# A change to a kernel

A Trainium2 kernel in raw Bass. Each change is traced through the code before it is run; then its result is given, and at the end why.

## The inputs

From the reference program:

~~~python
D_MODEL = 1024
BATCH = 1
SEQ = 256
DEPTH = 1
HEAD_DIM = 64
DA_HEADS = 4
DA_QK = DA_HEADS * 2 * HEAD_DIM
DA_V = DA_HEADS * 2 * HEAD_DIM
NA_HEADS = 8
NA_W = NA_HEADS * HEAD_DIM
GRID_W = 64
NA_ROWS = 8
NA_COLS = 16
Q_BLOCK = 128
D_FF = int(math.ceil(8 * D_MODEL / 3 / 256) * 256)
IN_COLS = 2 * DA_QK + DA_V + 3 * NA_W + 2 * D_MODEL
EPS = 1e-6
NEG = -1e30
MLA_HEADS = 8
MLA_NOPE_DIM = 64
MLA_ROPE_DIM = 32
MLA_QK_DIM = MLA_NOPE_DIM + MLA_ROPE_DIM
MLA_V_DIM = 64
MLA_WIDTH = MLA_HEADS * MLA_V_DIM
MLA_Q_RANK = 384
MLA_KV_RANK = 256
ROPE_THETA = 10000.0
GLA_HEADS = 4
GLA_DV = D_MODEL // 2
GLA_DK = GLA_DV // 2
GLA_HEAD_K = GLA_DK // GLA_HEADS
GLA_HEAD_V = GLA_DV // GLA_HEADS
GLA_GATE_RANK = 16
GLA_GATE_TAU = 16.0
GLA_CHUNK = 64
D_FF_2 = -(-8 * D_MODEL // (3 * 256)) * 256
NORM_EPS = 1e-6
IN_SIZES = (MLA_Q_RANK, MLA_KV_RANK, MLA_ROPE_DIM,
            GLA_DK, GLA_DK, GLA_DV, GLA_GATE_RANK, GLA_DV,
            D_MODEL, D_MODEL)
def setup_inputs(seed=0):
    out = dict(first_inputs(seed))
    for name, value in second_inputs(seed + 1).items():
        if name != "x":
            out[name + "_2"] = value
    return out
def setup_inputs(seed=0):
    import zlib
    import numpy as np
    out = dict(_drawn_inputs(seed))
    spreads = {}
    factors = {'subln_w': 3.056,
     'rpb': 2.714,
     'post_mix_w': 2.982,
     'pre_ffn_w': 3.124,
     'post_ffn_w': 4.538,
     'ln_mix_2': 6.456,
     'mla_norm_cq_2': 8.0,
     'mla_norm_ckv_2': 8.0,
     'gla_b_gate_2': 6.942,
     'gla_norm_2': 8.0,
     'ln_ffn_2': 16.566,
     'final_norm_2': 8.075}
    for name, (base, spread) in spreads.items():
        noise = np.random.default_rng([zlib.crc32(name.encode()), seed]).standard_normal(out[name].shape)
        drawn = base * np.exp(spread * noise) if base else spread * noise
        out[name] = __import__('jax').numpy.asarray(drawn.astype(out[name].dtype))
    for name, factor in factors.items():
        out[name] = (out[name] * factor).astype(out[name].dtype)
    return out
~~~

## The kernel

This version passes the check below. Parts that the changes do not touch are left out, as marked.

~~~python
import math
from contextlib import ExitStack
import concourse.bass as bass
from concourse import mybir
F32 = mybir.dt.float32
F32R = mybir.dt.float32r
I32 = mybir.dt.int32
U32 = mybir.dt.uint32
ALU = mybir.AluOpType
ACT = mybir.ActivationFunctionType
AX = mybir.AxisListType
P = 128
SEQ = 256
TOKS = SEQ // P
D = 1024
KD = D // P
D_FF = 2816
KF = D_FF // P
EPS = 1e-6
FAR = 1e30
BIG = 3e38
DA_HEADS, NA_HEADS, HD = 4, 8, 64
GRID, NA_ROWS, NA_COLS = 64, 8, 16
RPB_ROW, RPB_HEAD = 2 * NA_COLS - 1, (2 * NA_ROWS - 1) * (2 * NA_COLS - 1)
MLA_H, NOPE, ROPE, MLA_QK, MLA_V = 8, 64, 32, 96, 64
Q_RANK, KV_RANK = 384, 256
GLA_H, GLA_DK, GLA_DV, GLA_CHUNK = 4, 64, 128, 64
LEVELS = (32, 16, 8, 4, 2, 1)
RING = 9
LAG = 3
SUPER = [
    ("qk_a", ("w_in",), KD, ((0, 0, 512, 0), (0, 512, 512, 512))),
    ("v_a_q_b", ("w_in",), KD, ((0, 1024, 512, 0), (0, 1536, 512, 512))),
    ("k_b_v_b", ("w_in",), KD, ((0, 2048, 512, 0), (0, 2560, 512, 512))),
    ("gate_a", ("w_in",), KD, ((0, 3072, 512, 0), (0, 3584, 512, 512))),
# ... lines 36 to 57 left out
SC = {s[0]: s for s in SUPER}
FIRST, UNITS = {}, []
# ... lines 60 to 62 left out
def timeline(last=None):
    out = []
    def do(*step):
        return ("do",) + step
    def mm(name, group, tasks=(), lead=0, every=1):
        n = SC[name][2]
        items = [("mm", name, t, kt) for g in range(0, n, group) for t in range(TOKS)
                 for kt in range(g, min(g + group, n))]
        left = list(tasks)
        for i, it in enumerate(items):
            out.append(it)
            if it[3] == n - 1:
                out.append(("take", name, it[2]))
            if left and i >= lead and (i - lead) % every == 0:
                out.extend(left.pop(0))
        for rest in left:
            out.extend(rest)
    def whole(name, t, inside=None, behind=6):
        for kt in range(SC[name][2]):
            out.append(("mm", name, t, kt))
            if inside and kt == behind:
                out.append(inside)
        out.append(("take", name, t))
    def ffn(up, down, tag, nxt):
        whole(f"{up}0", 0, do("norm_turn", tag, 1), 6)
        whole(f"{up}0", 1, do("ffn_turn", f"{up}0", 0), 4)
        for j in range(1, 5):
            name = f"{up}{j}"
            mm(name, 4, [[do("ffn_turn", f"{up}{j - 1}", 1)], [do("ffn_turn", name, 0)]], 4, 11)
        whole(f"{up}5", 0, do("ffn_turn", f"{up}4", 1), 4)
        whole(f"{up}5", 1, do("ffn_turn", f"{up}5", 0), 6)
        tail = KF - KD
        for g in range(0, tail, 4):
            for t in range(TOKS):
                for kt in range(g, min(g + 4, tail)):
                    out.append(("mm", down, t, kt))
                    if (t, kt) == (0, 3):
                        out.append(do("ffn_turn", f"{up}5", 1))
        for t in range(TOKS):
            for kt in range(tail, KF):
                out.append(("mm", down, t, kt))
                if nxt and (t, kt) == (1, KF - 2):
                    out.append(do("norm_turn", nxt, 0))
            if nxt and t == 1:
                out.append(("ahead", FIRST[down] + KF + 5))
            out.append(("take", down, t))
    out.append(do("first_norm", 0))
    out.append(("ahead", 1))
    out.append(do("norm_turn", "mix", 0))
    out.append(do("first_norm", 1))
    whole("qk_a", 0, do("norm_turn", "mix", 1), 3)
    whole("qk_a", 1, do("setup"), 1)
    mm("v_a_q_b", 2, [[do("qk_a_turn", 0)], [do("qk_a_turn", 1)]], 1, 4)
    q = [[] for _ in range(24)]
    q[0].append(do("q_b_turn", 0))
    q[1].append(do("q_b_turn", 1))
    q[9].append(do("k_b_turn", 0))
    q[10].append(do("k_b_turn", 1))
    for i in range(8):
        q[i].append(do("score", "da", i))
        q[i + 1].append(do("combine", i))
        q[i + 2].append(do("turn_p", "da", i))
        q[i + 3].append(do("pv", "da", i))
        if i % 4 == 3:
            q[i + 4].append(do("da_norm", i // 4))
            q[i + 5].append(do("da_heads", i // 4))
            q[i + 6].append(do("turn_y", "da", i // 4))
    for i in range(8):
        q[10 + i].append(do("score", "na", i))
        q[12 + i].append(do("turn_p", "na", i))
        q[13 + i].append(do("pv", "na", i))
        if i % 4 == 3:
            q[14 + i].append(do("head_norm", "na", i // 4))
            q[15 + i].append(do("turn_y", "na", i // 4))
    FIRST_OF = ("da_norm", "head_norm", "score", "pv", "turn_p", "combine", "da_heads", "turn_y")
    order = lambda slot: sorted(slot, key=lambda st: FIRST_OF.index(st[1]) if st[1] in FIRST_OF else -1)
    q = [order(slot) for slot in q]
    mm("k_b_v_b", 1, q[0:8], 1, 2)
    mm("gate_a", 1, q[8:16], 1, 2)
    mm("gate_b", 1, q[16:24], 1, 2)
    mm("branch_a", 4)
    whole("branch_b", 0)
    whole("branch_b", 1, do("norm_turn", "merged", 0), 2)
    whole("out", 0, do("norm_turn", "merged", 1), 3)
    whole("out", 1, do("norm_turn", "ffn", 0), 6)
    ffn("up", "down", "ffn", None if last == 1 else "mix2")
    if last == 1:
        return out
    whole("latent", 0, do("norm_turn", "mix2", 1), 6)
    whole("latent", 1)
    mm("gla_qkv", 4, [[do("latent_turn", 0)], [do("latent_turn", 1)]], 4, 4)
    mm("gla_og", 4, [[do("gla_qk_turn", 0)], [do("gla_qk_turn", 1)]], 4, 4)
    g = [[] for _ in range(13)]
    g[0] = [do("gate_lr_turn", 0)]
# ... lines 157 to 165 left out
    g[12].append(do("gla_state"))
    mm("gate_a2", 1, g[0:8], 1, 2)
    mm("uq", 1, g[8:11], 1, 2)
    mm("ukv", 1, g[11:13], 1, 2)
    m = [[] for _ in range(16)]
    m[0] = [do("gla_output", 0), do("gla_output", 1)]
# ... lines 172 to 181 left out
    m = m[0:3] + [order(slot) for slot in m[3:]]
    mm("gate_b2", 1, m[0:8], 1, 2)
    mm("gla_o", 1, m[8:16], 0, 1)
    whole("mla_o", 0)
    whole("mla_o", 1, do("norm_turn", "merged2", 0), 2)
    whole("out2", 0, do("norm_turn", "merged2", 1), 3)
    whole("out2", 1, do("norm_turn", "ffn2", 0), 6)
    ffn("up2", "down2", "ffn2", None)
    return out
def program(nc, known, last, ins, out):
# ... lines 192 to 194 left out
    with ctx:
        def tick(name, key=None, by=1):
            if name not in sems:
                sems[name] = ctx.enter_context(nc.semaphore(name))
            counts[name] = counts.get(name, 0) + by
            marks[name, key] = counts[name]
            return sems[name], by
        def at(name, key=None):
            if name not in sems:
                sems[name] = ctx.enter_context(nc.semaphore(name))
            return sems[name], known.get((name, key), 1) if known else 1
        def last_of(name):
            return sems[name], counts[name]
        def sb(name, shape, dtype=F32, scope=ctx):
            return scope.enter_context(nc.sbuf_tensor(name, shape, dtype))
        hi = sb("weights_high", [P, RING, 1024], F32R)
        with ExitStack() as s:
            raw = sb("weights_raw", [P, RING, 1024], F32, s)
        lo = sb("weights_low", [P, RING, 1024], F32R)
        row = sb("row", [P, TOKS, D])
        hT = [sb("h_high", [P, KD, SEQ], F32R), sb("h_low", [P, KD, SEQ], F32R)]
        yT = [sb("y_high", [P, KD, SEQ], F32R), sb("y_low", [P, KD, SEQ], F32R)]
        gain = sb("gain", [P, 2, D])
        ident = sb("ident", [P, P])
        stats = sb("stats", [P, 256])
        half = sb("minus_half", [P, 4])
        lam = sb("lambda", [P, 4])
        pos_i = sb("positions", [P, TOKS], I32)
        pos_f = sb("positions_f", [P, TOKS])
        inv = sb("inverse_period", [P, 16])
# ... lines 225 to 230 left out
        after = sb("sum_after", [P, P])
        lmask = sb("level_mask", [P, 7, GLA_CHUNK])
        def sb1(name, shape, dtype=F32):
            return sb(name, shape, dtype, att1)
        with ExitStack() as att1:
# ... lines 236 to 244 left out
            gates1 = sb1("gates_1", [P, 2, TOKS, D])
            lam_in = sb1("lambda_in", [P, 4, HD])
            sub_w = sb1("subln_bc", [P, P])
            dist = sb1("distance", [P, TOKS, SEQ])
            nbias = sb1("minus_bias", [P, NA_HEADS, 6, GRID])
        x = sb("x", [P, TOKS, D])
        with ExitStack() as s:
# ... lines 252 to 259 left out
            ED = sb("level_decay", [P, 512], F32, s)
            QE = sb("level_q", [P, 2, SEQ], F32, s)
            gz, KE = QE, gl
            AC = sb("gla_attn_parts", [P, 2, 4, GLA_CHUNK], F32, s)
            AT = sb("gla_attn_T", [P, TOKS, 2, 2, 2, GLA_CHUNK], F32, s)
            dchunk = sb("chunk_decay", [P, 2, 4], F32, s)
            ST = sb("gla_states", [P, 3, 2, GLA_DV], F32, s)
# ... lines 267 to 291 left out
        acc = ctx.enter_context(nc.psum_tensor("acc", [P, 4, 512], F32))
        aux = [ctx.enter_context(nc.psum_tensor(f"aux{i}", [P, 512], F32)) for i in range(4)]
        def acc_of(t):
            return acc[:, 2 * t:2 * t + 2, :]
        free_col = [0]
        cols = {}
        def stat(key, n=1):
            if key not in cols:
                cols[key] = free_col[0]
                free_col[0] += n
                assert free_col[0] <= 256
            return stats[:, cols[key]:cols[key] + n]
        def operand(name, kt):
            if name in ("branch_a", "mla_o"):
                return yT, kt
            if name in ("branch_b", "gla_o"):
                return yT, 4 + kt
            if name == "uq":
                return yT, kt
            if name == "ukv":
                return yT, 3 + kt
            if name in ("down", "down2"):
                return (yT, kt) if kt < KD else (fT, kt - KD)
            return hT, kt
        OPERAND_READY = {"qk_a": "mix", "branch_a": "y_da", "branch_b": "y_na", "out": "merged", "up0": "ffn",
# ... lines 317 to 319 left out
        for st in steps:
            used_before.append(n_used)
            if st[0] == "mm" and st[2] == TOKS - 1:
                n_used += 1
        n_units = n_used
        def ahead_of(i):
            _, name, _, kt = steps[i]
            return max(used_before[i] + RING - LAG, FIRST[name] + kt + 2)
        names = [s_[0] for s_ in SUPER if FIRST[s_[0]] < n_units]
        def slot_free(u):
            name, kt = UNITS[u]
            return ("mm_done", (name, TOKS - 1)) if kt == SC[name][2] - 1 else ("weights_used", u)
        def unit_width(name):
            return sum(p_[2] for p_ in SC[name][3])
        def att_q(kind, hb, i):
            qt, n = divmod(i, 4)
            s_ = slice(qt * P, qt * P + P)
            if kind == "mla":
                return qmT[:, 2 * n + hb, s_]
            return (qaT if kind == "da" else qbT)[:, hb, n, s_]
        def att_k(kind, hb, i):
            qt, n = divmod(i, 4)
            if kind == "mla":
                return kmT[:, 2 * n + hb, 0:(qt + 1) * P]
            return (kaT if kind == "da" else kbT)[:, n, :]
        def att_keys(kind, i):
            return (i // 4 + 1) * P if kind == "mla" else SEQ
        probs = {"da": T1, "na": T1, "mla": T2}
        probs_T = {"da": PT1, "na": PT1, "mla": PT2}
        block = ctx.enter_context(nc.Block())
        @block.sync
        def _(sp):
            dram = ins
            def load_x(t):
                sp.dma_start(x[:, t, :], dram["x"][0, t * P:(t + 1) * P, :]).then_inc(*tick(f"x_loaded{t}", None, 16))
            def bc(ap, n=P):
                return ap.to_broadcast([n, ap.shape[-1]]) if ap.shape[0] == 1 else ap
            def load_small(dst, src, key):
                sp.dma_start(dst, src).then_inc(*tick("small_loaded", key, 16))
            def weights(u):
                name, kt = UNITS[u]
                slot = u % RING
                if u >= RING:
                    sp.wait_ge(*at(*slot_free(u - RING)))
                for m, c, w, d in SC[name][3]:
                    src = dram[SC[name][1][m]][0, kt * P:(kt + 1) * P, c:c + w]
                    sp.dma_start(raw[:, slot, d:d + w], src).then_inc(*tick(f"raw_loaded{slot}", u, 16))
            load_x(0)
            sp.dma_start(gain[:, 0, :], bc(dram["pre_mix_w"])).then_inc(*tick("gain0", "mix", 16))
            weights(0)
            load_x(1)
            for u in range(1, RING):
                weights(u)
            sp.dma_start(gain[:, 1, :], bc(dram["post_mix_w"])).then_inc(*tick("gain1", "out", 16))
            for n, name in enumerate(("lambda_q1", "lambda_k1", "lambda_q2", "lambda_k2")):
                load_small(lam_in[:, n, :], bc(dram[name]), name)
            load_small(sub_w[:, :], bc(dram["subln_w"]), "subln_w")
            for t in range(TOKS):
                load_small(pos_i[:, t:t + 1], dram["positions_2"][:, t * P:(t + 1) * P].rearrange("a p -> p a"),
                           "positions")
            flat = gates1.rearrange("p g t d -> p (g t d)")
            for r in range(2):
                for h in range(NA_HEADS):
                    src = bass.AP(tensor=dram["rpb"].tensor,
                                  offset=h * RPB_HEAD + (5 - r) * RPB_ROW + NA_COLS - 1 - (GRID - 1),
                                  ap=[[1, GRID], [RPB_ROW, 6], [1, GRID]])
                    dst = flat[r * GRID:(r + 1) * GRID, h * 6 * GRID:(h + 1) * 6 * GRID]
                    sp.dma_start(dst.rearrange("p (t j) -> p t j", t=6), src)\
                        .then_inc(*tick("bias_loaded", (r, h), 16))
            for u in range(RING, n_units):
                weights(u)
                if u == FIRST["gate_b"] + 4:
                    sp.wait_ge(*at("scored", ("da", 7)))
                    for t in range(TOKS):
                        sp.dma_start(x[:, t, :], dram["x"][0, t * P:(t + 1) * P, :])\
                            .then_inc(*tick("x_again", None, 16))
                if u == FIRST["up0"] + 4 and last != 1:
                    sp.wait_ge(*at("merged", ("merged", 1)))
                    for key, dst, src in (("cq", cq_w, bc(dram["mla_norm_cq_2"])),
                                          ("ckv", ckv_w, bc(dram["mla_norm_ckv_2"])),
                                          ("gln", gln_w, bc(dram["gla_norm_2"])),
                                          ("gb", gb_w, bc(dram["gla_b_gate_2"])),
                                          ("gate2", wg2, dram["gla_w_gate2_2"][0])):
                        sp.dma_start(dst[:, :], src).then_inc(*tick("small2_loaded", None, 16))
                if u == 20:
                    sp.wait_ge(*at("pool", "bias_masked"))
                    for g in range(2):
                        for t in range(TOKS):
                            sp.dma_start(gates1[:, g, t, :], bc(dram["b_gate"][:, g * D:(g + 1) * D]))\
                                .then_inc(*tick("gate_bias", None, 16))
            for t in range(TOKS):
                if last == 1:
                    sp.wait_ge(*at("residual", ("down", t)))
                    src = x[:, t, :]
                else:
                    sp.wait_ge(*at("normed", ("final", t)))
                    src = row[:, t, :]
                sp.dma_start(out[0, t * P:(t + 1) * P, :], src).then_inc(*tick("stored", t, 16))
            sp.wait_ge(*at("stored", TOKS - 1))
        @block.scalar
        def _(act):
            split = [0]
            def advance(n):
                while split[0] < min(n, n_units):
                    u = split[0]
                    w = unit_width(UNITS[u][0])
                    act.wait_ge(*at(f"raw_loaded{u % RING}", u))
                    nc.scalar.activation(hi[:, u % RING, 0:w], raw[:, u % RING, 0:w], ACT.Copy)\
                        .then_inc(*tick("high_ready", u))
                    split[0] += 1
            def turned_high(key, bank, n, dst, kt0, t, scale=1.0):
                act.wait_ge(*at("turned", key))
                nc.scalar.activation(dst[0][:, kt0:kt0 + n, t * P:(t + 1) * P],
                                     aux[bank][:, 0:n * P].rearrange("p (k s) -> p k s", k=n), ACT.Copy,
                                     scale=scale).then_inc(*tick("turned_high", key))
            def sum_squares(src, junk, key):
                nc.scalar.activation(junk, src, ACT.Square, accum_out=stat(("ss", key))).then_inc(
                    *tick("sumsq", key))
            def pre_norm(tag, t):
                sum_squares(x[:, t, :], row[:, t, :], (tag, t))
            def take(name, t):
                a0, a1 = acc[:, 2 * t, :], acc[:, 2 * t + 1, :]
                if name not in ("branch_a", "branch_b", "gla_o", "mla_o", "out2", "down2"):
                    act.wait_ge(*at("mm_done", (name, t)))
                if name == "qk_a":
                    nc.scalar.activation(row[:, t, :].rearrange("p (b c) -> p b c", b=2), acc_of(t), ACT.Copy)\
                        .then_inc(*tick("acc_act", (name, t)))
                elif name in ("v_a_q_b", "k_b_v_b"):
                    act.wait_ge(*at("turned", ("qk_a", t, 1) if name == "v_a_q_b" else ("q_b", t)))
                    nc.scalar.activation(row[:, t, 0:512], a1 if name == "v_a_q_b" else a0, ACT.Copy)\
                        .then_inc(*tick("acc_act", (name, t)))
                elif name in ("gate_a", "gate_b"):
# ... lines 452 to 491 left out
            def step(kind, *a):
                if kind == "first_norm":
                    act.wait_ge(*at(f"x_loaded{a[0]}"))
                    pre_norm("mix", a[0])
                elif kind == "setup":
                    act.wait_ge(*at("vec", "sin_args"))
                    nc.scalar.activation(sin[:, :, :], sin[:, :, :], ACT.Sin)
# ... lines 499 to 503 left out
                elif kind == "norm_turn":
# ... lines 505 to 508 left out
                    if t == TOKS - 1:
                        for n, table in enumerate((GAIN0, GAIN1)):
                            if tag in table:
                                key, src = table[tag]
                                src = ins[src]
                                src = src if len(src.shape) == 2 else src.rearrange("(a n) -> a n", a=1)
                                act.dma_start(gain[:, n, :], src.to_broadcast([P, D]))\
                                    .then_inc(*tick(f"gain{n}", key, 16))
                elif kind == "qk_a_turn":
                    t, = a
                    act.wait_ge(*at("turned", ("qk_a", t, 1)))
                    nc.scalar.activation(kaT[:, :, t * P:(t + 1) * P],
                                         aux[2 * t + 1][:, :].rearrange("p (k s) -> p k s", k=4), ACT.Copy)\
                        .then_inc(*tick("turned_out", ("k_a", t)))
                elif kind == "q_b_turn":
                    t, = a
                    act.wait_ge(*at("turned", ("q_b", t)))
                    for hb in range(2):
                        s = slice(hb * HD, hb * HD + HD)
                        i = nc.scalar.activation(qbT[s, hb, :, t * P:(t + 1) * P],
                                                 aux[2][s, :].rearrange("p (k s) -> p k s", k=4),
                                                 ACT.Copy, scale=-HD ** -0.5)
                    i.then_inc(*tick("turned_out", ("q_b", t)))
                elif kind == "k_b_turn":
# ... lines 533 to 537 left out
                elif kind == "score":
                    kind, i = a
                    n = att_keys(kind, i)
                    T = probs[kind]
                    act.wait_ge(*at("logits", (kind, i)))
                    for hb in range(2):
                        j = nc.scalar.activation(T[:, i % 2, hb * 256:hb * 256 + n], T[:, i % 2, hb * 256:hb * 256 + n],
                                                 ACT.Exp, scale=-1.0, bias=stat(("min", kind, i), 2)[:, hb:hb + 1],
                                                 accum_out=stat(("sum", kind, i // 4), 8)[
                                                     :, 2 * (i % 4) + hb:2 * (i % 4) + hb + 1])
                        j.then_inc(*tick("probs", (kind, i)))
# ... lines 549 to 640 left out
        def _(pe):
            reader = {}
            acc_reader = {}
            def operand_key(tag, t):
                if tag.startswith("y_"):
                    return ("y", tag[2:], t)
                return (tag, t, 1)
            def into(bank):
                if bank in reader:
                    pe.wait_ge(*at(*reader[bank]))
            def turn(key, bank, tiles, read):
                into(bank)
                for n, src in enumerate(tiles):
                    w = src.shape[-1]
                    i = nc.tensor.transpose(aux[bank][0:w, n * P:(n + 1) * P], src, ident[:, :])
                i.then_inc(*tick("turned", key))
                reader[bank] = read
            def slices(ap, n):
                return [ap[:, k * P:(k + 1) * P] for k in range(n)]
            ACC_READ = {"qk_a": ("acc_act",), "v_a_q_b": ("acc_act", "acc_vec"), "k_b_v_b": ("acc_act", "acc_vec"),
# ... lines 661 to 690 left out
            def step(kind, *a):
                if kind == "norm_turn":
                    tag, t = a
                    src = ("merged", (tag, t)) if tag.startswith("merged") else ("normed", (tag, t))
                    pe.wait_ge(*at(*src))
                    for b in range(2):
                        turn((tag, t, b), 2 * t + b, slices(row[:, t, 512 * b:512 * b + 512], 4),
                             ("turned_low", (tag, t, b)))
                elif kind == "qk_a_turn":
                    t, = a
                    pe.wait_ge(*at("acc_act", ("qk_a", t)))
                    for b, r in ((0, ("vec", ("q_a", t))), (1, ("turned_out", ("k_a", t)))):
                        turn(("qk_a", t, b), 2 * t + b, slices(row[:, t, 512 * b:512 * b + 512], 4), r)
                elif kind in ("q_b_turn", "k_b_turn"):
                    t, = a
                    pe.wait_ge(*at("acc_act", ("v_a_q_b" if kind == "q_b_turn" else "k_b_v_b", t)))
                    turn((kind[:3], t), 2, slices(row[:, t, 0:512], 4), ("turned_out", (kind[:3], t)))
                elif kind == "score":
# ... lines 709 to 725 left out
                elif kind == "turn_p":
                    kind, i = a
                    T = probs[kind]
# ... lines 729 to 878 left out
        def _(dve):
            split = [0]
            def advance(n):
                while split[0] < min(n, n_units):
                    u = split[0]
                    w = unit_width(UNITS[u][0])
                    dve.wait_ge(*at("high_ready", u))
                    nc.vector.tensor_tensor(lo[:, u % RING, 0:w], raw[:, u % RING, 0:w],
                                            hi[:, u % RING, 0:w].bitcast(F32), ALU.subtract)\
                        .then_inc(*tick("low_ready", u))
                    split[0] += 1
            def then(i):
                i.then_inc(*tick("vec_chain"))
                dve.wait_ge(*last_of("vec_chain"))
            def signal(i, name, key, wait=False):
                i.then_inc(*tick(name, key))
                if wait:
                    dve.wait_ge(*last_of(name))
            def turned_low(key, bank, n, dst, kt0, t, scale=1.0):
                dve.wait_ge(*at("turned_high", key))
                s = slice(t * P, (t + 1) * P)
                nc.vector.scalar_tensor_tensor(dst[1][:, kt0:kt0 + n, s],
                                               aux[bank][:, 0:n * P].rearrange("p (k s) -> p k s", k=n), scale,
                                               dst[0][:, kt0:kt0 + n, s].bitcast(F32), ALU.mult, ALU.subtract)\
                    .then_inc(*tick("turned_low", key))
            def normed(tag, t, g):
                dve.wait_ge(*at("rstd", (tag, t)))
                dve.wait_ge(*at(f"gain{g}", tag))
                nc.vector.scalar_tensor_tensor(row[:, t, :], x[:, t, :], stat(("rstd", (tag, t))), gain[:, g, :],
                                               ALU.mult, ALU.mult).then_inc(*tick("normed", (tag, t)))
            def bcast(ap, n):
                return ap.rearrange("p (k o) -> p k o", o=1).to_broadcast([P, ap.shape[1], n])
            def take(name, t):
# ... lines 912 to 939 left out
                elif name in ("out", "down"):
                    dve.wait_ge(*at("rstd", ("post_" + name, t)))
                    dve.wait_ge(*at("gain1", name))
                    signal(nc.vector.scalar_tensor_tensor(two(row[:, t, :]), acc_of(t),
                                                          stat(("rstd", ("post_" + name, t))), two(gain[:, 1, :]),
# ... lines 945 to 981 left out
                elif name == "uq":
# ... lines 983 to 987 left out
                    A = rt[:, 0, :, :, :].rearrange("p h a d -> p h (a d)")
                    B = rt[:, 1, :, :, :].rearrange("p h a d -> p h (a d)")
# ... lines 990 to 1006 left out
            def step(kind, *a):
# ... lines 1008 to 1016 left out
                elif kind == "qk_a_turn":
                    t, = a
                    dve.wait_ge(*at("turned", ("qk_a", t, 0)))
                    for c in range(2):
                        s = slice(c * HD, c * HD + HD)
                        i = nc.vector.tensor_tensor(
                            qaT[s, c, :, t * P:(t + 1) * P], aux[2 * t][s, :].rearrange("p (k s) -> p k s", k=4),
                            stat("q_scale", 4)[s, :].rearrange("p (k o) -> p k o", o=1).to_broadcast([HD, 4, P]),
                            ALU.mult)
                    signal(i, "vec", ("q_a", t))
                elif kind == "score":
                    kind, i = a
                    qt, n = divmod(i, 4)
                    T = probs[kind]
# ... lines 1031 to 1040 left out
                    for hb in range(2):
# ... lines 1042 to 1048 left out
                        nc.vector.tensor_tensor_reduce(
                            out=T[:, i % 2, hb * 256:hb * 256 + keys], in0=aux[i % 2][:, hb * 256:hb * 256 + keys],
                            in1=add, scale=scale, scalar=BIG, op0=ALU.add, op1=ALU.min,
                            accum_out=stat(("min", kind, i), 2)[:, hb:hb + 1]).then_inc(*tick("logits", (kind, i)))
                elif kind == "combine":
                    i, = a
                    T = T1[:, i % 2, :]
                    dve.wait_ge(*at("probs", ("da", i)))
                    if i == 0:
                        dve.wait_ge(*at("vec", "lambda"))
                    r = stat(("rsum", i), 2)
                    c = 2 * (i % 4)
                    then(nc.vector.reciprocal(r, stat(("sum", "da", i // 4), 8)[:, c:c + 2]))
                    then(nc.vector.tensor_scalar(r[:, 1:2], r[:, 1:2], lam[:, 2:3], None, ALU.mult))
                    then(nc.vector.tensor_scalar(T[:, 256:512], T[:, 256:512], r[:, 1:2], None, ALU.mult))
                    signal(nc.vector.scalar_tensor_tensor(T[:, 0:256], T[:, 0:256], r[:, 0:1], T[:, 256:512],
                                                          ALU.mult, ALU.subtract), "vec", ("combined", i))
                elif kind == "da_norm":
                    qt, = a
                    dve.wait_ge(*at("act", ("da_sq", qt)))
                    signal(nc.vector.tensor_reduce(stat(("ss", ("da", qt)), 4),
                                                   ob1.rearrange("p (h d) -> p h d", h=4), AX.X, ALU.add),
                           "sumsq_vec", ("da", qt))
                elif kind == "da_heads":
# ... lines 1073 to 1075 left out
                    signal(nc.vector.tensor_tensor(o, row[:, qt, 512:1024].rearrange("p (h d) -> p h d", h=4),
                                                   bcast(stat(("rstd", ("da", qt)), 4), P), ALU.mult),
                           "vec", ("heads", "da", qt), True)
                    signal(nc.vector.tensor_tensor(o, o, sub_w.rearrange("p (o d) -> p o d", o=1)
                                                   .to_broadcast([P, 4, P]), ALU.mult), "vec", ("y", "da", qt))
                elif kind == "head_norm":
                    kind, qt = a
                    dve.wait_ge(*at("pv_done", (kind, 4 * qt + 3)))
                    if kind == "na":
                        dve.wait_ge(*at("turned", ("y", "da", 1) if qt == 0 else ("y", "na", 0)))
                    r = stat(("sum", kind, qt), 8)
                    then(nc.vector.reciprocal(r, r))
                    o = ob1[:, :] if kind == "na" else ob2[:, qt, :]
                    i = nc.vector.tensor_tensor(o.rearrange("p (h d) -> p h d", h=8),
                                                aux[3].rearrange("p (h d) -> p h d", h=8), bcast(r, HD), ALU.mult)
                    i.then_inc(*tick("vec", ("heads", kind, qt)))
                    marks["vec", ("y", kind, qt)] = counts["vec"]
# ... lines 1093 to 1142 left out
                        dve.wait_ge(*at("pool", "level_masks"))
                    else:
                        dve.wait_ge(*at("vec", ("level", n - 1)))
                    for hb in range(2):
                        i = nc.vector.copy_predicated(
                            AC[:, hb, :, :],
                            lmask[:, n, :].bitcast(U32).rearrange("p (o j) -> p o j", o=1)
                            .to_broadcast([P, 4, GLA_CHUNK]),
                            aux[2 * (n % 2) + hb][:, 0:256].rearrange("p (k i) -> p k i", k=4))
                        i.then_inc(*tick("vec", ("level", n)))
                elif kind == "gla_state":
                    dve.wait_ge(*at("gla_done", "state"))
                    dve.wait_ge(*at("act", "dchunk"))
                    then(nc.vector.tensor_copy(ST[:, 0, :, :].rearrange("p f e -> p (f e)"), aux[2][:, 0:256]))
                    for c, b, col in ((1, 3, 0), (2, 2, 256)):
                        for f in range(2):
                            i = nc.vector.scalar_tensor_tensor(
                                ST[:, c, f, :], ST[:, c - 1, f, :], dchunk[:, f, c:c + 1],
                                aux[b][:, col + f * P:col + f * P + P], ALU.mult, ALU.add)
                            signal(i, "vec", "states", c == 1)
                elif kind == "gla_output":
                    t, = a
                    dve.wait_ge(*at("act", ("gla_sq", t)))
                    o = ob2[:, t, :].rearrange("p (h d) -> p h d", h=4)
                    signal(nc.vector.tensor_reduce(stat(("ss", ("gla", t)), 4), o, AX.X, ALU.add),
                           "sumsq_vec", ("gla", t))
                    dve.wait_ge(*at("rstd", ("gla", t)))
                    signal(nc.vector.tensor_tensor(o, aux[t].rearrange("p (h d) -> p h d", h=4),
                                                   bcast(stat(("rstd", ("gla", t)), 4), P), ALU.mult),
                           "vec", ("gla_heads", t))
            def setup():
                for i in range(16):
                    m = nc.vector.memset(inv[:, i:i + 1], 1.0 / (10000.0 ** (i / 16)))
                for n in range(4):
                    m = nc.vector.memset(stat("q_scale", 4)[:, n:n + 1], -HD ** -0.5 * 4.0 ** (n + 1))
                then(m)
                dve.wait_ge(*at("small_loaded", "positions"))
                then(nc.vector.tensor_copy(pos_f[:, :], pos_i[:, :]))
                for t in range(TOKS):
                    m = nc.vector.tensor_scalar(angle[:, t, :], inv[:, :], pos_f[:, t:t + 1], None, ALU.mult)
                then(m)
                magic = 1.5 * 2.0 ** 23
                then(nc.vector.tensor_scalar(turns[:, :, :], angle[:, :, :], 1 / (2 * math.pi), magic, ALU.mult, ALU.add))
                then(nc.vector.tensor_scalar(turns[:, :, :], turns[:, :, :], -magic, None, ALU.add))
                c1, c2 = 6.28125, 0.0019350051879882812
                c3 = 2 * math.pi - c1 - c2
                then(nc.vector.scalar_tensor_tensor(sin[:, :, :], turns[:, :, :], -c1, angle[:, :, :], ALU.mult, ALU.add))
                then(nc.vector.scalar_tensor_tensor(sin[:, :, :], turns[:, :, :], -c2, sin[:, :, :], ALU.mult, ALU.add))
                then(nc.vector.scalar_tensor_tensor(sin[:, :, :], turns[:, :, :], -c3, sin[:, :, :], ALU.mult, ALU.add))
                then(nc.vector.tensor_scalar(sin[:, :, :], sin[:, :, :], math.pi - 1e-6, -math.pi + 1e-6,
                                             ALU.min, ALU.max))
                then(nc.vector.scalar_tensor_tensor(angle[:, :, :], sin[:, :, :], -1.0, sin[:, :, :], ALU.mult, ALU.max))
                signal(nc.vector.tensor_scalar(angle[:, :, :], angle[:, :, :], -1.0, math.pi / 2, ALU.mult, ALU.add),
                       "vec", "sin_args")
                for n in range(2):
                    m = nc.vector.tensor_tensor_reduce(out=lam_in[:, 2 * n, :], in0=lam_in[:, 2 * n, :],
                                                       in1=lam_in[:, 2 * n + 1, :], scale=1.0, scalar=0.0, op0=ALU.mult,
                                                       op1=ALU.add, accum_out=lam[:, n:n + 1])
                    signal(m, "vec", "lambda_dots")
                nc.vector.tensor_scalar(sub_w[:, :], sub_w[:, :], 0.8, None, ALU.mult)
                dve.wait_ge(*at("pool", "iota"))
                nc.vector.scalar_tensor_tensor(dist[:, :, :], dist[:, :, :], -1.0, dist[:, :, :], ALU.mult, ALU.max)
                dve.wait_ge(*at("act", "lambda_exp"))
                then(nc.vector.tensor_tensor(lam[:, 2:3], lam[:, 0:1], lam[:, 1:2], ALU.subtract))
                signal(nc.vector.tensor_scalar(lam[:, 2:3], lam[:, 2:3], 0.8 - 0.6, None, ALU.add), "vec", "lambda", True)
            for i, st in enumerate(steps):
                if st[0] == "mm":
                    advance(ahead_of(i))
                elif st[0] == "take":
                    take(*st[1:])
                elif st[0] == "ahead":
                    advance(st[1])
                else:
                    step(*st[1:])
        @block.gpsimd
        def _(pool):
            g = nc.gpsimd
            def then(i):
                i.then_inc(*tick("pool_chain"))
                pool.wait_ge(*last_of("pool_chain"))
            def done(i, name, key):
                i.then_inc(*tick(name, key))
                pool.wait_ge(*last_of(name))
            def rstd(sem, key, n, width=1):
                pool.wait_ge(*at(sem, key))
                ms = stat(("ms", key), width)
                then(g.tensor_scalar(ms, stat(("ss", key), width), 1.0 / n, EPS, ALU.mult, ALU.add))
                done(g.tensor_tensor(stat(("rstd", key), width), ms, half[:, 0:width], ALU.pow), "rstd", key)
            def take(name, t):
                if name in ("out", "down"):
                    rstd("sumsq", ("post_" + name, t), D)
                elif name == "latent":
                    rstd("sumsq", ("cq", t), Q_RANK)
                    rstd("sumsq", ("ckv", t), KV_RANK)
                elif name == "gla_og":
                    pool.wait_ge(*at("acc_vec", (name, t)))
                    pool.wait_ge(*at("vec", "gln"))
                    s = sil[:, t, :].rearrange("p (h d) -> p h d", h=4)
                    done(g.tensor_tensor(s, s, gln_w.rearrange("p (o d) -> p o d", o=1).to_broadcast([P, 4, GLA_DV]),
# ... lines 1242 to 1286 left out
            for T in (qaT, qbT):
                for n in range(2):
                    done(g.memset(T[64 - 64 * n:128 - 64 * n, n, :, :], 0.0), "pool", "q_zero")
            pool.wait_ge(*at("bias_loaded", (1, NA_HEADS - 1)))
            flat = gates1.rearrange("p g t d -> p (g t d)")[:, 0:NA_HEADS * 6 * GRID]
            nb = nbias.rearrange("p h t j -> p (h t) j")
            then(g.tensor_scalar(nb, flat.rearrange("p (k j) -> p k j", j=GRID)[:, :, ::-1], -1.0, 0.0,
                                 ALU.mult, ALU.add))
            edge = NA_COLS // 2
            for r in range(2):
                s = slice(r * GRID, (r + 1) * GRID)
                part = nb[s, :, 0:GRID - NA_COLS]
                then(g.affine_select(out=part, in_=part, compare_op=ALU.is_ge, fill=FAR, base=edge,
                                     pattern=[[0, NA_HEADS * 6], [1, GRID - NA_COLS]], channel_multiplier=-1))
                part = nb[s, :, NA_COLS:GRID]
                done(g.affine_select(out=part, in_=part, compare_op=ALU.is_ge, fill=FAR, base=edge - 1 - NA_COLS,
                                     pattern=[[0, NA_HEADS * 6], [-1, GRID - NA_COLS]], channel_multiplier=1),
                     "pool", "bias_masked")
            then(g.memset(causal[:, :], 0.0))
# ... lines 1306 to 1316 left out
            for r in range(2):
                s = slice(64 * r, 64 * r + 64)
                then(g.affine_select(out=lmask[s, 0, :], in_=lmask[s, 0, :], compare_op=ALU.not_equal, fill=1.0,
                                     base=0, pattern=[[-1, 64]], channel_multiplier=1))
            for n, m in enumerate(LEVELS):
                part = lmask[:, n + 1, :].rearrange("p (b s) -> p b s", s=2 * m)[:, :, m:2 * m]
                then(g.memset(part, 1.0))
# ... lines 1324 to 1329 left out
            done(g.memset(half[:, :], -0.5), "pool", "level_masks")
            for i, st in enumerate(steps):
                if st == ("do", "gla_qk_turn", 0):
                    pool.wait_ge(*at("mm_done", ("latent", 1)))
# ... lines 1334 to 1337 left out
                if st[0] == "take":
                    take(*st[1:])
                elif st[0] in ("mm", "ahead"):
                    continue
                else:
                    step(*st[1:])
    return marks
_INS = ['x', 'pre_mix_w', 'w_in', 'b_gate', 'lambda_q1', 'lambda_k1', 'lambda_q2', 'lambda_k2', 'subln_w', 'rpb',
        'w_branch_a', 'w_branch_b', 'w_out', 'post_mix_w', 'pre_ffn_w', 'w_gate', 'w_up', 'w_down', 'post_ffn_w',
        'positions_2', 'ln_mix_2', 'w_in_2', 'mla_norm_cq_2', 'mla_w_uq_2', 'mla_norm_ckv_2', 'mla_w_ukv_2',
        'mla_w_o_2', 'gla_w_gate2_2', 'gla_b_gate_2', 'gla_norm_2', 'gla_w_o_2', 'w_out_2', 'ln_ffn_2',
        'ffn_w_gate_2', 'ffn_w_up_2', 'ffn_w_down_2', 'final_norm_2']
LAST = 2
def kernel(**inputs):
# ... lines 1352 to 1356 left out
    for _ in range(2):
        nc = _bacc.Bacc("TRN2", target_bir_lowering=False, num_devices=1)
        arrays, args = {}, {}
        for name in _INS:
            a = inputs[name]
            if name == 'rpb':
                a = a[..., ::-1]
            a = _np.ascontiguousarray(a)
            arrays[f"in_{name}_dram"] = a
            args[name] = nc.dram_tensor(f"in_{name}_dram", a.shape, _mybir.dt.from_np(a.dtype),
                                        kind="ExternalInput").ap()
        out = nc.dram_tensor("out_0_dram", (1, SEQ, D), _mybir.dt.float32, kind="ExternalOutput").ap()
# ... lines 1369 to 1372 left out
~~~

## The check

Each version is built for the chip and then run in the instruction-level simulator with its race detector on. The run must end, and the outputs must be finite and agree with the reference within bounds. A version can fail by a data race, a semaphore race, a deadlock, NaN or inf, wrong values, a read of memory that it has not written, or a refusal by the build. The simulator fills memory that was never written with NaN and refuses most reads of bytes that still belong to an earlier tile. The race detector takes semaphore waits and drains, with what follows from them, as order. Queue order serves between TensorE's matmuls and transposes, except in the row-tile case below; on another engine it does not order a compute instruction's write after an earlier compute instruction's read, whatever the distance. It also counts as data races, when nothing orders them, two engines on one PSUM bank and 32-partition quadrant, reads included; two matmuls from different row tiles of one tiling mode into one bank and quadrant; and two Pool instructions in which different Q7 cores both read or both write the same 16 partitions, the cores being counted from each operand's start partition. A wait on an engine's compute instruction covers its earlier compute instructions. Most reads of SBUF or PSUM bytes last written under another tensor's name are refused, padding included.

## Change 1, to the kernel above

~~~diff
--- before.py
+++ after.py
@@ -111,8 +111,8 @@
     out.append(do("norm_turn", "mix", 0))
     out.append(do("first_norm", 1))
     whole("qk_a", 0, do("norm_turn", "mix", 1), 3)
-    whole("qk_a", 1, do("setup"), 1)
-    mm("v_a_q_b", 2, [[do("qk_a_turn", 0)], [do("qk_a_turn", 1)]], 1, 4)
+    whole("qk_a", 1)
+    mm("v_a_q_b", 2, [[do("qk_a_turn", 0)], [do("qk_a_turn", 1)], [do("setup")]], 1, 4)
     q = [[] for _ in range(24)]
     q[0].append(do("q_b_turn", 0))
     q[1].append(do("q_b_turn", 1))
@@ -370,24 +370,27 @@
             load_x(1)
             for u in range(1, RING):
                 weights(u)
-            sp.dma_start(gain[:, 1, :], bc(dram["post_mix_w"])).then_inc(*tick("gain1", "out", 16))
-            for n, name in enumerate(("lambda_q1", "lambda_k1", "lambda_q2", "lambda_k2")):
-                load_small(lam_in[:, n, :], bc(dram[name]), name)
-            load_small(sub_w[:, :], bc(dram["subln_w"]), "subln_w")
-            for t in range(TOKS):
-                load_small(pos_i[:, t:t + 1], dram["positions_2"][:, t * P:(t + 1) * P].rearrange("a p -> p a"),
-                           "positions")
             flat = gates1.rearrange("p g t d -> p (g t d)")
-            for r in range(2):
-                for h in range(NA_HEADS):
-                    src = bass.AP(tensor=dram["rpb"].tensor,
-                                  offset=h * RPB_HEAD + (5 - r) * RPB_ROW + NA_COLS - 1 - (GRID - 1),
-                                  ap=[[1, GRID], [RPB_ROW, 6], [1, GRID]])
-                    dst = flat[r * GRID:(r + 1) * GRID, h * 6 * GRID:(h + 1) * 6 * GRID]
-                    sp.dma_start(dst.rearrange("p (t j) -> p t j", t=6), src)\
-                        .then_inc(*tick("bias_loaded", (r, h), 16))
+            def load_bias(r, h):
+                src = bass.AP(tensor=dram["rpb"].tensor,
+                              offset=h * RPB_HEAD + (5 - r) * RPB_ROW + NA_COLS - 1 - (GRID - 1),
+                              ap=[[1, GRID], [RPB_ROW, 6], [1, GRID]])
+                dst = flat[r * GRID:(r + 1) * GRID, h * 6 * GRID:(h + 1) * 6 * GRID]
+                sp.dma_start(dst.rearrange("p (t j) -> p t j", t=6), src)\
+                    .then_inc(*tick("bias_loaded", (r, h), 16))
             for u in range(RING, n_units):
                 weights(u)
+                if u == RING + 1:
+                    for n, name in enumerate(("lambda_q1", "lambda_k1", "lambda_q2", "lambda_k2")):
+                        load_small(lam_in[:, n, :], bc(dram[name]), name)
+                    load_small(sub_w[:, :], bc(dram["subln_w"]), "subln_w")
+                if u == RING + 2:
+                    for t in range(TOKS):
+                        load_small(pos_i[:, t:t + 1], dram["positions_2"][:, t * P:(t + 1) * P]
+                                   .rearrange("a p -> p a"), "positions")
+                if RING + 3 <= u < RING + 3 + NA_HEADS:
+                    for r in range(2):
+                        load_bias(r, u - RING - 3)
                 if u == FIRST["gate_b"] + 4:
                     sp.wait_ge(*at("scored", ("da", 7)))
                     for t in range(TOKS):
@@ -401,12 +404,13 @@
                                           ("gb", gb_w, bc(dram["gla_b_gate_2"])),
                                           ("gate2", wg2, dram["gla_w_gate2_2"][0])):
                         sp.dma_start(dst[:, :], src).then_inc(*tick("small2_loaded", None, 16))
-                if u == 20:
+                if u == 30:
                     sp.wait_ge(*at("pool", "bias_masked"))
                     for g in range(2):
                         for t in range(TOKS):
                             sp.dma_start(gates1[:, g, t, :], bc(dram["b_gate"][:, g * D:(g + 1) * D]))\
                                 .then_inc(*tick("gate_bias", None, 16))
+                    sp.dma_start(gain[:, 1, :], bc(dram["post_mix_w"])).then_inc(*tick("gain1", "out", 16))
             for t in range(TOKS):
                 if last == 1:
                     sp.wait_ge(*at("residual", ("down", t)))
@@ -1173,8 +1177,6 @@
             def setup():
                 for i in range(16):
                     m = nc.vector.memset(inv[:, i:i + 1], 1.0 / (10000.0 ** (i / 16)))
-                for n in range(4):
-                    m = nc.vector.memset(stat("q_scale", 4)[:, n:n + 1], -HD ** -0.5 * 4.0 ** (n + 1))
                 then(m)
                 dve.wait_ge(*at("small_loaded", "positions"))
                 then(nc.vector.tensor_copy(pos_f[:, :], pos_i[:, :]))
@@ -1205,6 +1207,9 @@
                 dve.wait_ge(*at("act", "lambda_exp"))
                 then(nc.vector.tensor_tensor(lam[:, 2:3], lam[:, 0:1], lam[:, 1:2], ALU.subtract))
                 signal(nc.vector.tensor_scalar(lam[:, 2:3], lam[:, 2:3], 0.8 - 0.6, None, ALU.add), "vec", "lambda", True)
+            for n in range(4):
+                m = nc.vector.memset(stat("q_scale", 4)[:, n:n + 1], -HD ** -0.5 * 4.0 ** (n + 1))
+            then(m)
             for i, st in enumerate(steps):
                 if st[0] == "mm":
                     advance(ahead_of(i))
~~~

### Trace

1. Hunks in order.
 - timeline: `do("setup")` leaves `whole("qk_a", 1, ...)` and becomes the third task of `mm("v_a_q_b", 2, ..., 1, 4)`.
 - sync, first part: `post_mix_w`, the lambda rows, `subln_w`, positions and the 16 bias loads leave the start. Lambda and `subln_w` now follow unit RING+1 = 10, positions follow unit 11, and bias head h follows unit 12+h. Touched: `gain[:, 1]`, `lam_in`, `sub_w`, `pos_i`, `gates1`; semaphores `small_loaded`, `bias_loaded`, `gain1`.
 - sync, second part: the `gate_bias` loads move from u == 20 to u == 30, with the `post_mix_w` load behind them.
 - vector: the `q_scale` memsets leave `setup()` and stand before the step loop, with their own `then(m)`.

2. Setup position. With KD = 8, qk_a has units 0-7, v_a_q_b 8-15, k_b_v_b 16-23, gate_a 24-31 and gate_b 32-39. The v_a_q_b items in groups of two run t0 kt0,1; t1 kt0,1; t0 kt2,3; t1 kt2,3; t0 kt4,5. Tasks fall at i = 1, 5, 9, so setup follows (t0, kt5). On the vector engine, `advance(ahead_of(i))` there has used_before = 8 + 4 = 12, so it reaches max(12 + 9 - 3, 8 + 5 + 2) = 18, i.e. units 0-17 split. Unit 17 needs the slot of unit 8, used at i = 2. No setup result is involved.

3. Can setup wait for ever on positions? They are issued after `weights(11)`, which waits for slot 2, that is `weights_used` 2, posted in qk_a t1 kt2. That precedes setup on every engine. On ACT and DVE, setup exchanges `sin_args` and `lambda_exp`, each within the same step and in the old order. Closed by the unchanged pair `act.wait_ge(*at("vec", "sin_args"))` and `dve.wait_ge(*at("act", "lambda_exp"))`; the remaining ACT lines are left out.

4. `small_loaded` count. Four lambda rows, one `subln_w` and two positions give 7 x 16 = 112. The key "positions" is overwritten by its second tick, so the wait is for 112, reachable only when all seven have landed. The emission order is kept. Thus `lam_in` and `sub_w`, which have no wait of their own in `setup()`, remain covered. The Trainium skill warns, on the DMA page, that a partial sum across transfers in flight proves nothing; here the wait is for the full sum.

5. What did the earlier setup supply to steps now ahead of it? `qk_a_turn` at i = 1 and 5 reads `stat("q_scale", 4)`. The memsets now run before the loop, and `then(m)` waits on the last of four, which covers the earlier ones. `stat` columns are keyed, so the changed allocation order only renumbers them. `then(m)` inside `setup()` now takes the last `inv` memset. `dist`, `lam` and `sub_w` are first wanted by score and combine in k_b_v_b, after setup; its last `signal(..., "vec", "lambda", True)` waits, which also covers `dist` and `sub_w`.

6. Bias loads and Pool, the chief suspicion. Pool has `pool.wait_ge(*at("bias_loaded", (1, NA_HEADS - 1)))` before its step loop. The last bias load now follows `weights(19)`, which needs unit 10 used, and already `weights(12)` needs unit 3 used at t1. PE needs the mix rows normalised, and those need `rstd` from Pool. Does Pool compute the mix `rstd` before that wait, or only in the loop? In the latter case there is a cycle. The only printed write of `half` comes after the wait, which speaks for the cycle; Pool lines 1242 to 1286 are left out.

7. Printed lines bearing on it: `x` is allocated after the `att1` stack closes, so it takes the first 8 KiB of the attention buffers. That explains the reload `x_again`, and the reload waits only on `scored ("da", 7)`. Bytes freed by that event are those of the da queries and keys: `qaT` is 2 x 4 x 256 x 4 = 8 KiB and `kaT` 4 x 256 x 4 = 4 KiB. An 8 KiB `x` must therefore overlap `qaT`. Pool's `g.memset(T[64 - 64 * n:...], 0.0)` clears halves of `qaT` at both n, over all its columns, and stands before the bias wait. It would destroy the first-loaded `x` unless the mix normalisation had already read it. As the base passes, Pool must be ordered behind the mix `normed` there, which needs the mix `rstd` issued earlier still, with an earlier value in `half`. The deduction rests on layout lines partly left out, but it answers the question: qk_a can start before the bias wait, and the cycle does not form.

8. With that, the bias loads run: `weights(19)` waits for unit 10, used at v_a_q_b t1 kt2 (i = 6), before setup at i = 9. If Pool's "iota" stood after the bias wait, setup would still get it, because PE reaches i = 6 without setup. No loop of waits.

9. Bias count and order. Now h is outer and r inner; u = 12 gives (0,0), (1,0), and u = 19 gives (0,7), (1,7). The last tick is still (1, 7), at 16 x 16 = 256, the full sum. Destination `gates1` lies beyond the 8 KiB of `x`, since at least the da tensors precede it, so later loading meets no reader of `x`.

10. u == 30. `weights(30)` waits for unit 21 (k_b_v_b kt5 t1). Then `pool "bias_masked"` is awaited; Pool's pre-loop work depends only on units through 10 and on the bias data. Leaving the gate at u == 20 would also have been reachable. `gate_bias` overwrites the raw bias after Pool read it. Its first consumer is the gate_a take, after units 24-31; unit 31 is issued afterwards without needing that take. Score na at q[10], in gate_a, wants `nbias` but not sync's gate.

11. `gain1`. The first tick is still sync's "out" at 16, as the sync block is traced first; the later loads on ACT come at `norm_turn` steps and count on from it. `take("out")` waits `at("gain1", "out")`, and unit 30 precedes out's units. No earlier reader of `gain[:, 1]` is printed, and the GAIN1 table is left out. For the key sequence to keep "out" first, the following load must already follow out's takes.

12. Weighing. Every moved load keeps its full-count wait, `q_scale` is written and awaited before its first read, and the shifted setup precedes its users. The riskiest access is the bias load behind `weights(19)` against Pool's pre-loop wait; it closes on `g.memset(T[64 - 64 * n:128 - 64 * n, n, :, :], 0.0)`, which needs the mix norm done first. The remaining doubt is a deadlock should the hidden Pool lines differ. The forecast is a pass.

Verdict before the run: it passes the check (chance of passing: 77 in 100).

### Result

The version passed the check. It also gave the right result on a Trainium2 chip.

## Why change 1 passed

A near version read memory that it had not written, or went out of bounds:

~~~text
RuntimeError: Attempt to read data for sbuf tensor stats (id: 16) accessed memory that's uninitialized
~~~

From that version to this one:

~~~diff
--- before.py
+++ after.py
@@ -1178,6 +1178,4 @@
                 for i in range(16):
                     m = nc.vector.memset(inv[:, i:i + 1], 1.0 / (10000.0 ** (i / 16)))
-                for n in range(4):
-                    m = nc.vector.memset(stat("q_scale", 4)[:, n:n + 1], -HD ** -0.5 * 4.0 ** (n + 1))
                 then(m)
                 dve.wait_ge(*at("small_loaded", "positions"))
@@ -1210,4 +1208,7 @@
                 then(nc.vector.tensor_tensor(lam[:, 2:3], lam[:, 0:1], lam[:, 1:2], ALU.subtract))
                 signal(nc.vector.tensor_scalar(lam[:, 2:3], lam[:, 2:3], 0.8 - 0.6, None, ALU.add), "vec", "lambda", True)
+            for n in range(4):
+                m = nc.vector.memset(stat("q_scale", 4)[:, n:n + 1], -HD ** -0.5 * 4.0 ** (n + 1))
+            then(m)
             for i, st in enumerate(steps):
                 if st[0] == "mm":
~~~

The easiest break was `stat("q_scale", 4)`. In `mm("v_a_q_b", 2, ..., 1, 4)` the tasks are now `qk_a_turn` 0, `qk_a_turn` 1, then `setup`. Vector's `qk_a_turn` multiplies `aux[2 * t]` by `stat("q_scale", 4)`, so both reads now come before `setup()`. The memsets therefore have to leave `setup()`. They stand before `for i, st in enumerate(steps):`, and `then(m)` waits on the last memset, which covers the three before it.

The near version differs only in keeping those memsets inside `setup()`. Its message names `stats` as uninitialized, which is the tensor that holds the `q_scale` columns. The message does not name the instruction; the only printed read of those columns is the one in `qk_a_turn`, and moving the four memsets ahead of it, with their wait, removed the fault.

The deciding rule is the check's: most reads of memory never written are refused, as this read of `stats` was.

The moved loads keep full-count waits: seven `small_loaded` transfers make 112 and sixteen `bias_loaded` transfers make 256. Unit 19 needs unit 10 used, which falls at i = 6 of v_a_q_b, before `setup` at i = 9.

The trace in hindsight. Step 5 decided it: it found the moved `q_scale` read and the line that covers it. It slips on `sub_w`, whose printed reader after setup is `da_heads`, first run in `gate_a`, not score or combine in k_b_v_b; the order after setup still holds. One unsupported step is 9: "Destination `gates1` lies beyond the 8 KiB of `x`, since at least the da tensors precede it". The declarations before `gates1` are left out, so the printed code does not give that placement. Step 7 has the same weakness: the overlap of `x` with `qaT` and the claim that Pool normalises the mix before its bias wait are inferred from left-out layout and Pool lines. Step 11's order of later `gain1` loads rests on the left-out table. The pass settles the doubt about a Pool cycle and finds no race on the moved loads in this build; it does not confirm the inferred layout.

To carry over. When a setup step is moved later in a schedule, list every buffer it writes and check each against the steps that now run before it; a small constant such as a scale column may need its writes left in front of the loop.
